# A change to a kernel

A Trainium2 kernel in Tile. Each change is traced through the code before it is run; then its result is given, and at the end why.

## The inputs

From the reference program:

~~~python
D_MODEL = 1024
BATCH = 1
SEQ = 512
DEPTH = 1
HEAD_DIM = 64
N_HEADS = D_MODEL // HEAD_DIM
DIL_HEADS = N_HEADS // 2
SB_HEADS = N_HEADS - DIL_HEADS
DIL_WIDTH = DIL_HEADS * HEAD_DIM
SB_WIDTH = SB_HEADS * HEAD_DIM
QKV_WIDTH = 3 * DIL_WIDTH + 3 * SB_WIDTH
DILATED_BRANCHES = ((128, 1), (512, 4), (2048, 16))
ROPE_DIM = HEAD_DIM // 4
ROPE_THETA = 500000.0
Q_BLOCK = 128
PEER_HEADS = 8
N_SUBKEYS = 128
N_EXPERTS = N_SUBKEYS * N_SUBKEYS
PEER_KEY_DIM = 256
PEER_TOPK = 16
TOKEN_BLOCK = 128
LN_EPS = 1e-5
DEEPNORM_ALPHA = (2.0 * DEPTH) ** 0.25
DEEPNORM_BETA = (8.0 * DEPTH) ** -0.25
kernel_name = "hybrid_dilated_stickbreak_peer_deepnorm"
_drawn_inputs = setup_inputs
def setup_inputs(seed: int = 0) -> dict:
    key = jax.random.key(seed)
    ks = jax.random.split(key, 12)
    f32 = jnp.float32
    x = jax.random.normal(ks[0], (BATCH, SEQ, D_MODEL), f32)
    col_scale = jnp.concatenate([
        jnp.ones((2 * DIL_WIDTH,), f32), jnp.full((DIL_WIDTH,), DEEPNORM_BETA, f32),
        jnp.ones((2 * SB_WIDTH,), f32), jnp.full((SB_WIDTH,), DEEPNORM_BETA, f32)])
    w_in = jax.random.normal(ks[1], (DEPTH, D_MODEL, QKV_WIDTH), f32) * (D_MODEL ** -0.5) * col_scale
    w_out = jax.random.normal(ks[2], (DEPTH, D_MODEL, D_MODEL), f32) * (D_MODEL ** -0.5) * DEEPNORM_BETA
    ln1_g = 1.0 + 0.02 * jax.random.normal(ks[3], (DEPTH, D_MODEL), f32)
    ln1_b = 0.02 * jax.random.normal(ks[4], (DEPTH, D_MODEL), f32)
    peer_wq = jax.random.normal(ks[5], (DEPTH, D_MODEL, PEER_HEADS * PEER_KEY_DIM), f32) * (D_MODEL ** -0.5)
    peer_sub_keys = jax.random.normal(ks[6], (DEPTH, PEER_HEADS, 2, N_SUBKEYS, PEER_KEY_DIM // 2), f32) \
        * ((PEER_KEY_DIM // 2) ** -0.5)
    peer_u = jax.random.normal(ks[7], (DEPTH, N_EXPERTS, D_MODEL), f32) * (D_MODEL ** -0.5)
    peer_v = jax.random.normal(ks[8], (DEPTH, N_EXPERTS, D_MODEL), f32) * DEEPNORM_BETA * (PEER_HEADS ** -0.5)
    ln2_g = 1.0 + 0.02 * jax.random.normal(ks[9], (DEPTH, D_MODEL), f32)
    ln2_b = 0.02 * jax.random.normal(ks[10], (DEPTH, D_MODEL), f32)
    return {"x": x, "w_in": w_in, "w_out": w_out, "ln1_g": ln1_g, "ln1_b": ln1_b,
            "peer_wq": peer_wq, "peer_sub_keys": peer_sub_keys, "peer_u": peer_u,
            "peer_v": peer_v, "ln2_g": ln2_g, "ln2_b": ln2_b}
def setup_inputs(seed=0):
    import zlib
    import numpy as np
    out = dict(_drawn_inputs(seed))
    spreads = {}
    factors = {}
    for name, (base, spread) in spreads.items():
        noise = np.random.default_rng([zlib.crc32(name.encode()), seed]).standard_normal(out[name].shape)
        drawn = base * np.exp(spread * noise) if base else spread * noise
        out[name] = __import__('jax').numpy.asarray(drawn.astype(out[name].dtype))
    for name, factor in factors.items():
        out[name] = (out[name] * factor).astype(out[name].dtype)
    return out
~~~

## The kernel

This version passes the check below. Parts that the changes do not touch are left out, as marked.

~~~python
from contextlib import ExitStack
from itertools import cycle
import numpy as np
import concourse.bass as bass
import concourse.tile as tile
from concourse import mybir
from concourse._compat import with_exitstack
F32 = mybir.dt.float32
F32R = mybir.dt.float32r
BF16 = mybir.dt.bfloat16
I32 = mybir.dt.int32
U32 = mybir.dt.uint32
AF = mybir.ActivationFunctionType
OP = mybir.AluOpType
AX = mybir.AxisListType
PSUM = bass.MemoryType.PSUM
P = 128
S = 512
D = 1024
KD = D // P
NT = S // P
HD = 64
NH = 8
PH = 8
TOPK = 16
NSEL = PH * TOPK
ALPHA = float(np.float32(2.0 ** 0.25))
# ... lines 28 to 30 left out
CUTS = [16, 8, 5, 4, 3, 2, 2, 2] + [1] * 8
OFFS = [sum(CUTS[:i]) for i in range(16)]
NCAND = sum(CUTS)
def make_consts():
    half = 8
    inv_freq = (np.float32(500000.0) ** (-np.arange(half, dtype=np.float32) * np.float32(2.0) / np.float32(16))).astype(np.float32)
    ang = np.arange(S, dtype=np.float32)[:, None] * inv_freq[None, :]
    c, s_ = np.cos(ang), np.sin(ang)
    cs = np.concatenate([c, c, -s_, s_], axis=1).astype(np.float32)
    cs = np.ascontiguousarray(cs.reshape(NT, P, 32).transpose(1, 0, 2))
# ... lines 41 to 43 left out
    for delta in range(NT - 1, -1, -1):
        d = delta * P + t - s
        mult = ((d >= 0) & (d <= 128)).astype(np.float64) + ((d >= 0) & (d % 4 == 0)) + ((d >= 0) & (d % 16 == 0))
        with np.errstate(divide="ignore"):
            blocks.append(np.where(mult > 0, -np.log(mult), -NEG))
    mask_a = np.concatenate(blocks, axis=1).astype(np.float32)
    mask_b = np.where(t < s, 0.0, NEG).astype(np.float32)
    tri = np.where(t >= s, -1.0, 0.0).astype(np.float32)
    offs = np.array(OFFS, np.float32)
    doff = np.diff(np.array([0] + OFFS, np.float32))
    iota = np.arange(16, dtype=np.float32)
    small = np.concatenate([offs, doff, iota, np.arange(P, dtype=np.float32)])
    small = np.ascontiguousarray(np.broadcast_to(small[None, :], (P, 48 + P)).astype(np.float32))
    return {"c_cs": cs, "c_maska": mask_a, "c_maskb": mask_b, "c_tri": tri, "c_small": small,
            "c_ident": np.eye(P, dtype=np.float32)}
PARTS = (0,), (1, 2, 3)
SPAN = slice(0, P), slice(P, S)
ND = S - 2 * P
GRP = 16
NG32 = ND // GRP
CG = 8
TG = 4
# ... lines 66 to 72 stand in the diff
GB1, GB2 = 5, 4
NG = 4 * P
GEND = P - 8
WBUF = 4
GST = 64
MAGIC = 12582912.0
PRE = 2 * P - 8
@with_exitstack
def build(ctx, nc, tc, a):
    def open_pool(stack, name, side, bufs=1, space=None):
        kw = {"space": space} if space is not None else {}
        return stack.enter_context(tc.tile_pool(name=name, bufs=bufs, side=side, **kw))
    const = open_pool(ctx, "const", "left")
    keep = open_pool(ctx, "keep", "left")
# ... lines 87 to 92 left out
    xsp = open_pool(rqs, "xsp", "right")
    wsp = open_pool(rqs, "wsp", "right")
    rq = open_pool(rqs, "rq", "right")
    wst = open_pool(ctx, "wst", "left", 2)
    qs = ExitStack()
    qkv = open_pool(qs, "qkv", "left")
    work = open_pool(qs, "work", "left", 2)
    qws = ExitStack()
    qw = open_pool(qws, "qw", "left")
    def high(pool, src, shape, nm, bufs=2):
        hi = pool.tile(shape, F32R, name=nm + "h", bufs=bufs)
        lo = pool.tile(shape, F32R, name=nm + "l", bufs=bufs)
        nc.scalar.activation(hi, src, AF.Copy)
        return hi, lo
    def low(src, parts):
        nc.vector.tensor_sub(parts[1], src, parts[0].bitcast(F32))
    def mm3(ps, ah, al, bh, bl, first, last, **kw):
        nc.tensor.matmul(ps, ah, bh, start=first, stop=False, **kw)
        nc.tensor.matmul(ps, ah, bl, start=False, stop=False, **kw)
        nc.tensor.matmul(ps, al, bh, start=False, stop=last, **kw)
    def wload(src, shape):
        w = wst.tile(shape, F32, name="w", bufs=WBUF)
        nc.sync.dma_start(w, src)
        parts = high(wsp, w, shape, "w")
        low(w, parts)
        return parts
    def bank(nm):
        return (ps_h if nm == "h" else ps_f).tile([P, 512], F32, name=nm, bufs={"h": 2, "mm": 3}.get(nm, 1))
    def half_stats(r, st, i):
        nc.vector.bn_stats(st[:, i], r[:, i * 512:(i + 1) * 512])
    def stats_tile():
        return keep.tile([P, 2, 6], F32, name="st", bufs=4)
    def stats(st):
        mv = keep.tile([P, 2], F32, name="mv", bufs=2)
        nc.vector.bn_aggr(mv, st.rearrange("p a b -> p (a b)"))
        w = keep.tile([P, 4], F32, name="lw", bufs=2)
        nc.vector.tensor_scalar_add(w[:, 0:1], mv[:, 1:2], EPS)
        nc.scalar.activation(w[:, 1:2], w[:, 0:1], AF.Ln)
        nc.scalar.activation(w[:, 2:3], w[:, 1:2], AF.Exp, scale=-0.5)
        nc.vector.tensor_mul(w[:, 3:4], w[:, 2:3], w[:, 2:3])
        nc.vector.tensor_mul(w[:, 3:4], w[:, 3:4], w[:, 0:1])
        nc.vector.tensor_scalar(w[:, 3:4], w[:, 3:4], -0.5, 1.5, op0=OP.mult, op1=OP.add)
        nc.vector.tensor_mul(w[:, 2:3], w[:, 2:3], w[:, 3:4])
        return mv, w[:, 2:3]
    def transpose4(src):
        tr = bank("tr").rearrange("p (j t) -> p j t", j=4)
        for j in range(4):
            nc.tensor.transpose(tr[:, j], src[:, j * P:(j + 1) * P], ident)
        return tr
    nc.scalar.preload_act_table_set("natural_log_exp_and_others")
    ones = const.tile([P, 1], F32, name="ones")
# ... lines 144 to 157 stand in the diff
    qA, qB = {}, {}
    v = qkv.tile([P, NT, D], F32, name="v")
    ident = const.tile([P, P], F32, name="c_ident")
# ... lines 161 to 181 stand in the diff
        t2 = qw.tile([P, NH, 16], F32, name="t2")
        nc.vector.tensor_mul(t1, q[:, :, 0:16], c_[:, :, 0:16].to_broadcast([P, NH, 16]))
        nc.vector.tensor_mul(t2[:, :, 0:8], q[:, :, 8:16], c_[:, :, 16:24].to_broadcast([P, NH, 8]))
        nc.vector.tensor_mul(t2[:, :, 8:16], q[:, :, 0:8], c_[:, :, 24:32].to_broadcast([P, NH, 8]))
        nc.vector.tensor_add(q[:, :, 0:16], t1, t2)
    def turn(q, dst):
        tr = bank("tr").rearrange("p (j t) -> p j t", j=4)
# ... lines 189 to 250 stand in the diff
        z = work.tile([P, NH], F32, name="z", bufs=3)
        rz = work.tile([P, NH], F32, name="rz", bufs=3)
        po = bank("h")
        for h in range(NH):
            rows = slice((h % 2) * 64, (h % 2) * 64 + 64)
            ps = bank(next(tags))
            nc.tensor.matmul(ps[:, :n], qA[tb > 0][rows, h // 2, max(tb - 1, 0) * P:max(tb, 1) * P], kA[rows, h // 2, :n], start=True, stop=True)
            s_ = work.tile([P, 512], F32, name="su", bufs=4)
            nc.vector.tensor_tensor_reduce(s_[:, :n], ps[:, :n], maska[:, (3 - tb) * P:], 1.0, 3.0e38,
                                           op0=OP.add, op1=OP.min, accum_out=nm[:, h:h + 1])
            nc.scalar.activation(s_[:, :n], s_[:, :n], AF.Exp, bias=nm[:, h:h + 1], scale=-1.0, accum_out=z[:, h:h + 1])
            tr = ps.rearrange("p (b t) -> p b t", b=4)
            for kb in range(tb + 1):
                nc.tensor.transpose(tr[:, kb], s_[:, kb * P:(kb + 1) * P], ident)
            pT = s_.rearrange("p (b t) -> p b t", b=4)
            nc.scalar.activation(pT[:, :tb + 1], tr[:, :tb + 1], AF.Copy)
            for kb in range(tb + 1):
                nc.tensor.matmul(po[:, h * HD:(h + 1) * HD], pT[:, kb], v[:, kb, h * HD:(h + 1) * HD], start=kb == 0, stop=kb == tb)
            yield
        o = work.tile([P, 512], F32, name="o", bufs=3)
        nc.vector.reciprocal(rz, z)
        nc.vector.tensor_mul(o.rearrange("p (h d) -> p h d", h=NH), po.rearrange("p (h d) -> p h d", h=NH), rz[:, :, None].to_broadcast([P, NH, HD]))
        done.append((o, tb, 0))
    def heads_b(tb, done):
        n = (tb + 1) * P
        po = bank("h")
        for h in range(NH):
            rows = slice((h % 2) * 64, (h % 2) * 64 + 64)
            ps = bank(next(tags)).rearrange("p (b t) -> p b t", b=4)
            for kb in range(tb + 1):
                nc.tensor.matmul(ps[:, kb], kB[rows, h // 2, kb * P:(kb + 1) * P], qB[tb > 0][rows, h // 2, max(tb - 1, 0) * P:max(tb, 1) * P],
                                 start=kb == 0, stop=False, skip_group_check=True)
            nc.tensor.matmul(ps[:, tb], identb, maskb, start=False, stop=True, skip_group_check=True)
            zf = ps.rearrange("p b t -> p (b t)")[:, :n]
            u = work.tile([P, 512], F32, name="su", bufs=4)
            nc.scalar.activation(u[:, :n], zf, AF.Abs)
            nc.scalar.activation(u[:, :n], u[:, :n], AF.Exp, scale=-1.0)
            nc.scalar.activation(u[:, :n], u[:, :n], AF.Ln, bias=ones)
            nc.vector.scalar_tensor_tensor(u[:, :n], zf, 0.0, u[:, :n], op0=OP.max, op1=OP.add)
# ... lines 290 to 294 left out
            for kb in range(tb + 1):
                nc.tensor.matmul(po[:, h * HD:(h + 1) * HD], at[:, kb], v[:, kb, 512 + h * HD:512 + (h + 1) * HD], start=kb == 0, stop=kb == tb)
            yield
        o = work.tile([P, 512], F32, name="o", bufs=3)
        nc.scalar.activation(o, po, AF.Copy)
        done.append((o, tb, 4))
    def xcol(tb, ks):
        return x1[:, ks] if tb == 1 else xf[:, ks, (tb - 2) * P:(tb - 1) * P]
    def place(done):
        for o, tb, k0 in done:
            tr = transpose4(o)
            if tb:
                nc.scalar.activation(xcol(tb, slice(k0, k0 + 4)), tr, AF.Copy)
                continue
            nc.scalar.activation(x0(slice(k0, k0 + 4)), tr, AF.Copy)
        done.clear()
    def attend_a(tb):
        done = []
        yield from heads_a(tb, done)
        place(done)
    def attend_b(tb):
        done = []
        yield from heads_b(tb, done)
        place(done)
    def x0(ks):
        return x0f[:, ks]
    def until(main, side, ratio):
        n = 0
        for _ in main:
            n += 1
            while n >= ratio:
                n -= ratio
                next(side, None)
    def chain(*steps):
        for s_ in steps:
            yield from s_
    def run(*steps):
        ratio = steps[-1] if isinstance(steps[-1], tuple) else (1,) * len(steps)
        for _ in mix(*steps[:len(ratio)], ratio):
            pass
    def mix(*steps):
        ratio = steps[-1]
        live = [(s_, r) for s_, r in zip(steps, ratio)]
        while live:
            for s_, r in list(live):
                for _ in range(r):
                    if next(s_, s_) is s_:
                        live.remove((s_, r))
                        break
                    yield
    def head(steps, n):
        for _ in range(n):
            if next(steps, steps) is steps:
                return
            yield
    sts = {}
    top, topi = {}, {}
    def add_out(tb, c, ps):
        sl = slice(c * 512, (c + 1) * 512)
        nc.vector.scalar_tensor_tensor(x2[:, tb, sl], x2[:, tb, sl], ALPHA, ps, op0=OP.mult, op1=OP.add)
# ... lines 355 to 357 left out
    def wraw(src, shape):
        w = wst.tile(shape, F32, name="w", bufs=WBUF)
        nc.sync.dma_start(w, src)
        return w
    def project_first():
        for c in range(2):
            ps = bank("h")
            for kq in range(4):
                w = wraw(a["w_out"][c, kq], [P, 2, 512])
                for k in range(2):
                    kk = 2 * kq + k
                    nc.tensor.matmul(ps, x0(kk), w[:, k], start=kk == 0, stop=kk == KD - 1)
                yield
            add_out(0, c, ps)
    wo, ln1 = {}, []
    def project_out(tb, tag):
        for c in range(2):
            ps = bank(tag)
            for kq in range(4):
                if tb == 1:
                    wo[c, kq] = wop.tile([P, 2, 512], F32, name=f"wo{c}{kq}")
                    nc.sync.dma_start(wo[c, kq], a["w_out"][c, kq])
                for k in range(2):
                    kk = 2 * kq + k
                    nc.tensor.matmul(ps, xcol(tb, kk), wo[c, kq][:, k], start=kk == 0, stop=kk == KD - 1)
                yield
            add_out(tb, c, ps)
    def normalize(tb):
        t = [] if tb == 0 else ln1
        if not t:
            for n in ("ln1_g", "ln1_b"):
                t.append(wst.tile([P, D], F32, name="w", bufs=WBUF) if tb == 0 else wop.tile([P, D], F32, name=n))
# ... lines 390 to 397 stand in the diff
            ks = slice(4 * g, 4 * g + 4)
            if tb:
                nc.scalar.activation(xcol(tb, ks), tr, AF.Copy)
            else:
                nc.scalar.activation(x0(ks), tr, AF.Copy)
        yield
    def topk16(tb, i, sc):
        s2 = rq.tile([P, P], F32, name="s2", bufs=3)
        nc.vector.max(top[tb][:, i, 0:8], sc)
        nc.vector.max_index(topi[tb][:, i, 0:8], top[tb][:, i, 0:8], sc)
        nc.vector.match_replace(s2, top[tb][:, i, 0:8], sc, FMIN)
        nc.vector.max(top[tb][:, i, 8:16], s2)
        nc.vector.max_index(topi[tb][:, i, 8:16], top[tb][:, i, 8:16], s2)
    def keys(c):
        skT = wst.tile([P, 2, P], F32, name="skT", bufs=2)
        nc.sync.dma_start(skT, a["skT"][:, 2 * c:2 * c + 2])
        return skT
    def tops(tbs):
        for tb in tbs:
            p = r1 if tb == 1 else rp
            top[tb] = p.tile([P, 16, 16], F32, name=f"top{tb}")
            topi[tb] = p.tile([P, 16, 16], U32, name=f"topi{tb}")
    def query_first():
        tops((0,))
        ws = [wraw(a["peer_wq"][:, 0, kh], [P, 4, 256]) for kh in range(2)]
        for c in range(8):
            skT = keys(c)
            sc = rq.tile([P, 3, P], F32, name="sc", bufs=2)
            for j in range(2):
                sl = slice(j * P, (j + 1) * P)
                ps = bank("h")[:, :P]
                for kk in range(KD):
                    nc.tensor.matmul(ps, ws[kk // 4][:, kk % 4, sl], x0(kk), start=kk == 0, stop=kk == KD - 1)
                qT = rq.tile([P, 3 * P], F32, name="qT", bufs=2)[:, :P]
                nc.scalar.activation(qT, ps, AF.Copy)
                psc = bank("ab"[j])[:, :P]
                nc.tensor.matmul(psc, qT, skT[:, j], start=True, stop=True)
                nc.scalar.activation(sc[:, j], psc, AF.Copy)
            if c < 7:
                ws = [wraw(a["peer_wq"][:, c + 1, kh], [P, 4, 256]) for kh in range(2)]
            for j in range(2):
                topk16(0, 2 * c + j, sc[:, j])
            yield
    def query_rest():
        tbs = PARTS[1]
        n = len(tbs) * P
        tops(tbs)
        def raw(c):
            ws = []
            for kh in range(2):
                ws.append(wq.tile([P, 4, 256], F32, name="wq", bufs=4))
# ... lines 449 to 451 left out
        for c in range(8):
            nxt = raw(c + 1) if c < 7 else None
            skT = keys(c)
            for j in range(2):
                sl = slice(j * P, (j + 1) * P)
                ps = bank("ab"[j])[:, :n]
                for kk in range(KD):
                    for cols, x_ in ((slice(0, P), x1), (slice(P, n), xf)):
                        nc.tensor.matmul(ps[:, cols], ws[kk // 4][:, kk % 4, sl], x_[:, kk], start=kk == 0 and x_ is x1, stop=kk == KD - 1, skip_group_check=True)
                qT = rq.tile([P, 3 * P], F32, name="qT", bufs=2)
                nc.scalar.activation(qT, ps, AF.Copy)
                psc = bank("mm")[:, :n]
                for t in range(len(tbs)):
                    sl = slice(t * P, (t + 1) * P)
                    nc.tensor.matmul(psc[:, sl], qT[:, sl], skT[:, j], start=True, stop=True)
                sc = rq.tile([P, 3, P], F32, name="sc", bufs=2)
                nc.scalar.activation(sc.rearrange("p t n -> p (t n)"), psc, AF.Copy)
                for t, tb in enumerate(tbs):
# ... lines 470 to 490 stand in the diff
            nc.vector.match_replace(c2, best[:, h, 0:8], cand[:, h], FMIN)
# ... lines 492 to 536 stand in the diff
            yield
            for w_ in (8, 4, 2):
                nc.vector.tensor_add(eq[:, :, :w_], eq[:, :, :w_], eq[:, :, w_:2 * w_])
# ... lines 540 to 546 stand in the diff
            nc.tensor.transpose(tr[:, j], s_, ident)
        s1 = rp.tile([P, P], BF16, name="s1", bufs=2)
        sg = rp.tile([P, 2, P], F32, name="sg", bufs=2)
        nc.scalar.activation(s1, tr[:, 0], AF.Copy)
        nc.scalar.activation(sg, tr[:, 1:3], AF.Copy)
        gate[tb] = s1, sg
# ... lines 553 to 574 stand in the diff
            if j == P - 1:
                nc.scalar.activation(hs, hs, AF.Gelu)
                nc.vector.tensor_mul(hs, hs, gate_)
                nc.vector.tensor_scalar_mul(x, x, ALPHA)
        elif j == 1:
            nc.vector.tensor_scalar_mul(yg[0], u, hs[:, j:j + 1])
        else:
            acc = (x, yg[0])[j % 2]
            nc.vector.scalar_tensor_tensor(acc, u, hs[:, j:j + 1], acc, op0=OP.mult, op1=OP.add)
        if kind and j == P - 1:
            nc.vector.tensor_add(x, x, yg[0])
    done = issued = 0
    limit = 0
    def gathers(n):
        nonlocal done, issued
        while done < n:
            ahead_ = GB1 + GB2 if g2 else GB1
            while issued < min(done + ahead_ - 1, limit):
                gus[issued] = gather(issued)
                issued += 1
# ... lines 595 to 601 stand in the diff
        return t
    maska = wcl("c_maska", [P, NT * P])
    tri = wcl("c_tri", [P, P])
    maskbf = work.tile([P, 512], F32, name="su", bufs=4)[:, :P]
# ... lines 606 to 611 stand in the diff
    nc.vector.memset(mones, -1.0)
    us, usp, gls, vs, vsp, acts, gts, gate = {}, {}, {}, {}, {}, {}, {}, {}
    steps = [(tb, t) for tb in (2, 3) for t in range(0, P, TG)]
    NS = len(steps)
    hot1, hot, hot2, gps, stages = {}, {}, {}, {}, {}
    def one_hot_b(s):
        if s < NS:
            tb, t = steps[s]
            hot1[s] = gb.tile([P, P, TG], BF16, name="o1b", bufs=GBUF)
            nc.vector.tensor_tensor(hot1[s], gate[tb][0][:, None, t:t + TG].to_broadcast([P, P, TG]), iob, op=OP.is_equal)
    def one_hot_2(s):
        if s < NS:
            tb, t = steps[s]
            hot2[s] = gb.tile([P, TG, P], F32, name="o2")
            nc.vector.tensor_tensor(hot2[s], gate[tb][1][:, 0, t:t + TG, None].to_broadcast([P, TG, P]),
                                    iota[:, None, :].to_broadcast([P, TG, P]), op=OP.is_equal)
    def gated(s):
        if s < NS:
# ... lines 630 to 632 left out
            for j in range(TG):
                nc.scalar.activation(hot[s][:, j], o1b[:, :, j], AF.Copy, scale=gate[tb][1][:, 1, t + j:t + j + 1])
    def g_mm(s):
        o1, o2 = hot.pop(s), hot2.pop(s)
        gps[s] = bank(("a", "b", "mm", "mm", "mm")[s % 5])
        for j in range(TG):
            nc.tensor.matmul(gps[s][:, j * P:(j + 1) * P], o2[:, j], o1[:, j], start=True, stop=True)
    def g_out(s):
# ... lines 641 to 643 left out
        nc.scalar.activation(stages[0][:, :, t0:t0 + TG], gps.pop(s).rearrange("p (j i) -> p i j", j=TG), AF.Copy)
# ... lines 645 to 647 left out
    def load_u(c):
        if c < P:
            us[c] = wst.tile([P, KD, P], F32, name="w", bufs=WBUF)
            nc.sync.dma_start(us[c], a["uT"][c])
    def gelu(c, ps):
        if c % 2 == 0:
            gls[c // 2] = up.tile([P, 2, ND], F32, name="gl", bufs=LEAD // 2 + 2)
        nc.scalar.activation(gls[c // 2][:, c % 2], ps[:, :ND], AF.Gelu)
    hps = {}
    def h_part(c, k0, k1):
        if k0 == 0:
            hps[c] = ps_h.tile([P, 512], F32, name="h", bufs=2)
        for k in range(k0, k1):
            nc.tensor.matmul(hps[c][:, :ND], us[c][:, k], xf[:, k], start=k == 0, stop=k == KD - 1)
        if k1 == KD:
            del us[c]
    def h_mm(c):
        if c < P:
            h_part(c, 0, KD)
            gelu(c, hps.pop(c))
    ahead = iter([(c, k) for c in range(LEAD) for k in range(KD)])
    def run_ahead(n):
        out = None
        for _ in range(n):
            nxt_ = next(ahead, None)
            if nxt_ is None:
                break
            c, k = nxt_
            if c == k == 0:
                for i in range(3):
                    load_u(i)
            if k == 0:
                load_u(c + 3)
                if c and c - 1 in hps:
                    out = c - 1
            h_part(c, k, k + 1)
        if out is not None:
            gelu(out, hps.pop(out))
    def whole_ahead():
        for _ in range(2):
# ... lines 688 to 703 stand in the diff
    g2.append(open_pool(ctx, "g2", "right"))
    yg.append(g2[0].tile([P, D], F32, name="yg"))
    r1 = open_pool(ctx, "r1", "right")
    rp = open_pool(rqs, "rp", "right")
    wqs = ExitStack()
    x1 = open_pool(wqs, "x1p", "right").tile([P, KD, P], F32, name="x1")
    wos = ExitStack()
    wop = open_pool(wos, "wop", "right")
    limit = 2 * P
    gs = gathers(2 * P)
    place(rest)
    tags = cycle(("a", "b", "mm", "mm"))
    run(attend_b(1), head(gs, 28), (1, 4))
    run(attend_b(2), chain(project_out(1, "mm"), normalize(1)), head(gs, 32), (1, 1, 4))
    run(attend_b(3), chain(project_out(2, "mm"), normalize(2)), head(gs, 32), (1, 1, 4))
    run(project_out(3, "mm"), head(gs, 16), (1, 2))
    run(normalize(3))
# ... lines 721 to 723 left out
    rq = open_pool(wqs, "rq", "right")
    wq = open_pool(wqs, "wq", "right")
    until(query_rest(), mix(whole_ahead(), head(gs, 46), (1, 10)), 0.4)
# ... lines 727 to 730 left out
    rq = open_pool(rqs, "rq", "right")
    gb = open_pool(rqs, "gb", "right", 2)
    iob = gb.tile([P, P, TG], BF16, name="iob", bufs=1)
    nc.vector.tensor_copy(iob, iota[:, :, None].to_broadcast([P, P, TG]))
# ... lines 735 to 743 left out
    with tc.manual_schedule():
        for i, _ in enumerate(route_steps(2)):
            if i % 3 == 0:
                run_ahead(KD)
# ... lines 748 to 751 left out
        third = route_steps(3)
        for s in range(NS):
# ... lines 754 to 756 left out
            if next(third, third) is third or s > NS - GSTEP:
                for _ in head(gs, 1):
# ... lines 759 to 766 left out
        rq = open_pool(ctx, "rq", "right")
# ... lines 768 to 771 left out
        def split_v(c, part=3):
            if c < P:
                if part & 1:
                    k = c % 3 if c >= P - 9 else 0
                    if k:
                        pool, nm, n = ((gat, "g", GB1), (g2[0], "g2", GB2))[k - 1]
                        vsp[c] = [pool.tile([P, D], F32R, name=nm, bufs=n) for _ in range(2)]
                    else:
                        vsp[c] = [vp.tile([P, D], F32R, name="v" + s_, bufs=3) for s_ in "hl"]
                    nc.scalar.activation(vsp[c][0], vs[c], AF.Copy)
                if part & 2:
                    low(vs.pop(c), vsp[c])
        for c, k in ahead:
            if k == 0:
                load_u(c + 3)
            h_part(c, k, KD)
            if c - 1 in hps:
                gelu(c - 1, hps.pop(c - 1))
            for _ in range(KD - 1 - k):
                next(ahead)
            for _ in head(gs, 3):
                pass
        gelu(LEAD - 1, hps.pop(LEAD - 1))
        late = route_steps(1)
        for _ in head(late, 15):
# ... lines 797 to 801 left out
        def act_prep(c, n, part=3):
            if part & 1:
# ... lines 804 to 807 left out
                if c >= P - 12:
                    ah, al = (up.tile([P, 2, ND], F32R, name="gl", bufs=LEAD // 2 + 2) for _ in range(2))
# ... lines 810 to 812 left out
                nc.scalar.activation(ah, gl, AF.Copy)
# ... lines 814 to 819 left out
        def y_mm(t, c, halves=(0, 1)):
# ... lines 821 to 823 left out
            for n, (s_, w_) in enumerate(terms):
# ... lines 825 to 827 left out
        def final(tb):
# ... lines 829 to 841 left out
            mv, rs = stats(st)
# ... lines 843 to 878 left out
        for c in range(P - KT):
# ... lines 880 to 898 left out
            if c == P - LEAD:
# ... lines 900 to 902 left out
                for n in ("ln2_g", "ln2_b"):
                    ln2.append(wst.tile([P, D], F32, name="w", bufs=WBUF))
# ... lines 905 to 924 left out
        "w_in": np.stack([by_tile(f["w_in"].reshape(D, 6, 512)[:, g], g) for g in (1, 2, 0, 4, 5, 3)]),
# ... lines 926 to 947 left out
~~~

## The check

Each version is built for the chip and then run in the instruction-level simulator with its race detector on. The run must end, and the outputs must be finite and agree with the reference within bounds. A version can fail by a data race, a semaphore race, a deadlock, NaN or inf, wrong values, a read of memory that it has not written, or a refusal by the build. The simulator fills memory that was never written with NaN and refuses most reads of bytes that still belong to an earlier tile. Tile gives a tile its slot at its first write; tiles of one tag take their slots in the order in which the code first writes them, while other ready work may be reordered; a deadlock over slots is found when the kernel is built.

## Change 1, to the kernel above

~~~diff
--- before.py
+++ after.py
@@ -66,7 +66,8 @@
 LEAD = 30
 KT = 6
 MIXB = (2, 1, 2)
-PRE0 = 40
+PRE0 = 56
+PRE1 = 7
 HSTEP = 2
 GSTEP = 24
 GBUF = 3
@@ -144,14 +145,13 @@
     nc.vector.memset(ones, 1.0)
     x2 = keep.tile([P, NT, D], F32, name="x2")
     gate0 = keep.tile([P, NSEL], F32, name="gate0")
-    eidx = keep.tile([P, NSEL], I32, name="eidx")
+    eidx = [[keep.tile([P, NSEL // 2], I32, name=f"eidx{t}{e}") for e in range(2)] for t in range(2)]
     hg = keep.tile([P, NSEL], F32, name="hg")
     gate1 = keep.tile([P, NSEL], F32, name="gate1")
-    eidx1 = keep.tile([P, NSEL], I32, name="eidx1")
     hg1 = keep.tile([P, NSEL], F32, name="hg1")
     gd = tc.dram_tile([P, P // CG, NG32 - 1, CG, GRP], F32, name="gd")
-    xh = xsp.tile([P, KD, S], F32R, name="x2h")
-    xl = xsp.tile([P, KD, S], F32R, name="x2l")
+    xh = xsp.tile([P, KD, S - P], F32R, name="x2h")
+    xl = xsp.tile([P, KD, S - P], F32R, name="x2l")
     x0f = xsp.tile([P, KD, P], F32, name="x0f")
     kA = qkv.tile([P, 4, S], F32, name="kA")
     kB = qkv.tile([P, 4, S], F32, name="kB")
@@ -161,21 +161,13 @@
     cs = const.tile([P, NT, 32], F32, name="c_cs")
     small = const.tile([P, 48 + P], F32, name="c_small")
     iota = small[:, 48:]
+    smallb = const.tile([P, 48], BF16, name="smallb")
     def xs(tb, k):
-        sl = slice(tb * P, (tb + 1) * P)
+        sl = slice((tb - 1) * P, tb * P)
         return xh[:, k, sl], xl[:, k, sl]
-    def xm(pair, k):
-        return xh[:, k, SPAN[pair]], xl[:, k, SPAN[pair]]
-    def um(ps, n):
-        return ps.rearrange("p (b t) -> p b t", b=n)
-    def load_x(pair, k):
-        t = qw.tile([P, 3 * P], F32, name="xt", bufs=2)[:, :P * len(PARTS[pair])]
-        nc.sync.dma_start(t, a["xT"][:, k, SPAN[pair]])
-        return t
-    def split_x(pair, k, t):
-        h, l = xm(pair, k)
-        nc.scalar.activation(h, t, AF.Copy)
-        nc.vector.tensor_sub(l, t, h.bitcast(F32))
+    def split_x(k, t):
+        nc.scalar.activation(xh[:, k], t, AF.Copy)
+        nc.vector.tensor_sub(xl[:, k], t, xh[:, k].bitcast(F32))
     def rotary(q, tb):
         c_ = cs[:, tb, None, :]
         t1 = qw.tile([P, NH, 16], F32, name="t1")
@@ -189,62 +181,79 @@
         for j in range(4):
             nc.tensor.transpose(tr[:, j], q[:, 2 * j:2 * j + 2].rearrange("p h d -> p (h d)"), ident)
         nc.scalar.activation(dst, tr, AF.Copy)
-    def project_in(pair):
-        tbs = PARTS[pair]
-        n = len(tbs)
-        for g, (kind, dst, scale) in enumerate((("rot", kA, 1.0), ("tok", 0, 1.0), ("rot", qA, -0.125), ("t", kB, 1.0),
-                                                ("tok", 512, 1.0), ("t", qB, 0.125))):
-            if isinstance(dst, dict):
-                dst[pair] = qkv.tile([P, 4, n * P], F32, name=f"q{'AB'[dst is qB]}{pair}")
-                dst = dst[pair]
-            elif kind != "tok":
-                dst = dst[:, :, SPAN[pair]]
-            pst = None if kind == "t" and pair else [bank("mm") for _ in range(n)]
+    GROUPS = ("rot", kA, 1.0), ("tok", 0, 1.0), ("rot", qA, -0.125), ("t", kB, 1.0), ("tok", 512, 1.0), ("t", qB, 0.125)
+    def target(g, pair):
+        dst = GROUPS[g][1]
+        if isinstance(dst, dict):
+            dst[pair] = qkv.tile([P, 4, len(PARTS[pair]) * P], F32, name=f"q{'AB'[dst is qB]}{pair}")
+            return dst[pair]
+        return dst if isinstance(dst, int) else dst[:, :, SPAN[pair]]
+    def place_tok(tb, kind, dst, scale, ps):
+        if kind == "tok":
+            nc.scalar.activation(v[:, tb, dst:dst + 512], ps, AF.Copy)
+            return
+        q = qw.tile([P, NH, HD], F32, name="q", bufs=2)
+        nc.scalar.activation(q.rearrange("p h d -> p (h d)"), ps, AF.Copy, scale=scale)
+        if kind == "rot":
+            rotary(q, tb)
+        turn(q, dst)
+    def project_block0():
+        for g, (kind, _, scale) in enumerate(GROUPS):
+            dst = target(g, 0)
+            ps = bank("mm")
             wd, kn = (256, 4) if kind == "t" else (512, 2)
             for i in range(4):
                 ch, kq = (i // 2, i % 2) if kind == "t" else (0, i)
+                w = wst.tile([P, kn, wd], F32, name="w", bufs=WBUF)
                 src = a["w_in"][g, i].rearrange("p (k c) -> p k c", k=kn)
+                if g == i == 0:
+                    for k in range(2):
+                        (nc.scalar, nc.sync)[k].dma_start(w[:, k], src[:, k])
+                        (nc.sync, nc.scalar)[k].dma_start(x0f[:, 2 * k:2 * k + 2], a["xT"][:, 2 * k:2 * k + 2, :P])
+                    nc.scalar.dma_start(x0f[:, 4:], a["xT"][:, 4:, :P])
+                else:
+                    nc.sync.dma_start(w, src)
+                for k in range(kn):
+                    kk = kn * kq + k
+                    nc.tensor.matmul(ps[:, ch * wd:(ch + 1) * wd], x0f[:, kk], w[:, k], start=kk == 0, stop=kk == KD - 1)
+                yield
+            if g == 0:
+                for t, n_ in ((ident, "c_ident"), (cs, "c_cs"), (small, "c_small")):
+                    nc.gpsimd.dma_start(t, a[n_])
+            place_tok(0, kind, dst, scale, ps)
+    def project_in():
+        tbs = PARTS[1]
+        n = len(tbs)
+        for g, (kind, _, scale) in enumerate(GROUPS):
+            dst = target(g, 1)
+            pst = None if kind == "t" else [bank("mm") for _ in range(n)]
+            wd, kn = (256, 4) if kind == "t" else (512, 2)
+            for i in range(4):
+                ch, kq = (i // 2, i % 2) if kind == "t" else (0, i)
                 if g == 0:
-                    w = wst.tile([P, 2, 512], F32, name="w", bufs=WBUF)
-                    wh, wl = (wsp.tile([P, 2, 512], F32R, name=n_, bufs=2) for n_ in ("wh", "wl"))
-                    xt = []
                     for k in range(2):
-                        (nc.scalar if pair == 0 else nc.sync).dma_start(w[:, k], src[:, k])
-                        xt.append(load_x(pair, 2 * kq + k))
-                    for k in range(2):
-                        nc.scalar.activation(wh[:, k], w[:, k], AF.Copy)
-                        split_x(pair, 2 * kq + k, xt[k])
-                        low(w[:, k], (wh[:, k], wl[:, k]))
-                else:
-                    wh, wl = wload(src, [P, kn, wd])
-                if kind == "t" and pair and kq == 0:
+                        t = qw.tile([P, 3 * P], F32, name="xt", bufs=2)
+                        nc.sync.dma_start(t, a["xT"][:, 2 * kq + k, P:])
+                        split_x(2 * kq + k, t)
+                wh, wl = wload(a["w_in"][g, i].rearrange("p (k c) -> p k c", k=kn), [P, kn, wd])
+                if kind == "t" and kq == 0:
                     pst = [bank("mm") for _ in range(2)]
                 for k in range(kn):
                     kk = kn * kq + k
-                    if kind == "t" and pair:
+                    if kind == "t":
                         for j in range(2):
                             sl = slice(j * P, (j + 1) * P)
-                            mm3(pst[j][:, :n * P], wh[:, k, sl], wl[:, k, sl], *xm(pair, kk), kk == 0, kk == KD - 1)
+                            mm3(pst[j][:, :n * P], wh[:, k, sl], wl[:, k, sl], xh[:, kk], xl[:, kk], kk == 0, kk == KD - 1)
                     else:
                         for t in range(n):
-                            mm3(pst[t][:, ch * wd:(ch + 1) * wd], *xs(tbs[t], kk), wh[:, k], wl[:, k], kk == 0, kk == KD - 1)
-                if kind == "t" and pair and kq == 1:
+                            mm3(pst[t], *xs(tbs[t], kk), wh[:, k], wl[:, k], kk == 0, kk == KD - 1)
+                if kind == "t" and kq == 1:
                     for j in range(2):
                         nc.scalar.activation(dst[:, 2 * ch + j], pst[j][:, :n * P], AF.Copy, scale=scale)
                 yield
-            if pair == 0 and g == 0:
-                for t, n_ in ((ident, "c_ident"), (cs, "c_cs"), (small, "c_small")):
-                    nc.gpsimd.dma_start(t, a[n_])
-            if kind == "tok":
+            if kind != "t":
                 for t in range(n):
-                    nc.scalar.activation(v[:, tbs[t], dst:dst + 512], pst[t], AF.Copy)
-            elif kind == "rot" or pair == 0:
-                for t in range(n):
-                    q = qw.tile([P, NH, HD], F32, name="q", bufs=2)
-                    nc.scalar.activation(q.rearrange("p h d -> p (h d)"), pst[t], AF.Copy, scale=scale)
-                    if kind == "rot":
-                        rotary(q, tbs[t])
-                    turn(q, dst[:, :, t * P:(t + 1) * P])
+                    place_tok(tbs[t], kind, dst if kind == "tok" else dst[:, :, t * P:(t + 1) * P], scale, pst[t])
     def heads_a(tb, done):
         n = (tb + 1) * P
         nm = work.tile([P, NH], F32, name="nm", bufs=3)
@@ -390,8 +399,10 @@
                 nc.sync.dma_start(t[-1], a[n].to_broadcast([P, D]))
         r = x2[:, tb]
         mv, rs = stats(sts[tb])
-        nc.vector.scalar_tensor_tensor(r, r, mv[:, 0:1], t[0], op0=OP.subtract, op1=OP.mult)
-        nc.vector.scalar_tensor_tensor(r, r, rs, t[1], op0=OP.mult, op1=OP.add)
+        for g in range(2):
+            sl = slice(g * 512, (g + 1) * 512)
+            nc.vector.scalar_tensor_tensor(r[:, sl], r[:, sl], mv[:, 0:1], t[0][:, sl], op0=OP.subtract, op1=OP.mult)
+            nc.vector.scalar_tensor_tensor(r[:, sl], r[:, sl], rs, t[1][:, sl], op0=OP.mult, op1=OP.add)
         yield
         for g in range(2):
             tr = transpose4(r[:, g * 512:(g + 1) * 512])
@@ -470,21 +481,26 @@
                     topk16(tb, 2 * c + j, sc[:, t])
                 yield
             ws = nxt
-    def route_steps(tb):
-        tv = top[tb].rearrange("p (h c) k -> p h c k", c=2)
-        topf = rq.tile([P, 8, 2, 16], F32, name="topf", bufs=1)
-        nc.vector.tensor_copy(topf.rearrange("p h c k -> p (h c k)"), topi[tb].rearrange("p i k -> p (i k)"))
-        topb = rq.tile([P, PH, 16], BF16, name="topb", bufs=1)
+    def route_steps(tb, h0=0, n=PH):
+        hs = slice(h0, h0 + n)
+        ks = slice(h0 * 16, (h0 + n) * 16)
+        NK = n * 16
+        def rt(shape, nm, dt=F32):
+            return rq.tile(shape, dt, name=nm, bufs=1)
+        tv = top[tb].rearrange("p (h c) k -> p h c k", c=2)[:, hs]
+        topf = rt([P, n, 2, 16], "topf")
+        nc.vector.tensor_copy(topf.rearrange("p h c k -> p (h c k)"), topi[tb][:, 2 * h0:2 * (h0 + n)].rearrange("p i k -> p (i k)"))
+        topb = rt([P, n, 16], "topb", BF16)
         nc.vector.tensor_copy(topb, topf[:, :, 1])
-        cand = rq.tile([P, PH, NCAND], F32, name="cand", bufs=1)
+        cand = rt([P, n, NCAND], "cand")
         for i in range(8):
             c = CUTS[i]
-            nc.vector.tensor_add(cand[:, :, OFFS[i]:OFFS[i] + c], tv[:, :, 1, 0:c], tv[:, :, 0, i:i + 1].to_broadcast([P, PH, c]))
-        nc.vector.tensor_add(cand[:, :, OFFS[8]:NCAND], tv[:, :, 0, 8:16], tv[:, :, 1, 0:1].to_broadcast([P, PH, 8]))
+            nc.vector.tensor_add(cand[:, :, OFFS[i]:OFFS[i] + c], tv[:, :, 1, 0:c], tv[:, :, 0, i:i + 1].to_broadcast([P, n, c]))
+        nc.vector.tensor_add(cand[:, :, OFFS[8]:NCAND], tv[:, :, 0, 8:16], tv[:, :, 1, 0:1].to_broadcast([P, n, 8]))
         yield
-        best = rq.tile([P, PH, 16], F32, name="best", bufs=1)
-        posu = rq.tile([P, PH, 16], U32, name="posu", bufs=1)
-        for h in range(PH):
+        best = rt([P, n, 16], "best")
+        posu = rt([P, n, 16], "posu", U32)
+        for h in range(n):
             c2 = rq.tile([P, NCAND], F32, name="c2", bufs=2)
             nc.vector.max(best[:, h, 0:8], cand[:, h])
             nc.vector.max_index(posu[:, h, 0:8], best[:, h, 0:8], cand[:, h])
@@ -492,45 +508,50 @@
             nc.vector.max(best[:, h, 8:16], c2)
             nc.vector.max_index(posu[:, h, 8:16], best[:, h, 8:16], c2)
             yield
-        gt_ = (gate0, gate1)[tb].rearrange("p (h k) -> p h k", h=PH) if tb < 2 else rq.tile([P, PH, 16], F32, name="gate", bufs=1)
-        nc.vector.tensor_sub(gt_, best, best[:, :, 0:1].to_broadcast([P, PH, 16]))
+        gt_ = (gate0, gate1)[tb][:, ks].rearrange("p (h k) -> p h k", h=n) if tb < 2 else rt([P, n, 16], "gate")
+        nc.vector.tensor_sub(gt_, best, best[:, :, 0:1].to_broadcast([P, n, 16]))
         nc.scalar.activation(gt_, gt_, AF.Exp)
-        pos = rq.tile([P, NSEL], F32, name="pos", bufs=1)
+        pos = rt([P, NK], "pos")
         nc.vector.tensor_copy(pos, posu.rearrange("p h k -> p (h k)"))
-        t64 = rq.tile([P, PH, 16], F32, name="t64", bufs=1)
+        posb = rt([P, NK], "posb", BF16)
+        nc.vector.tensor_copy(posb, pos)
+        t64 = rt([P, n, 16], "t64")
         nc.vector.tensor_scalar_mul(t64, topf[:, :, 0], 64.0)
-        d0 = rq.tile([P, PH, 16], F32, name="d0", bufs=1)
+        d0 = rt([P, n, 16], "d0")
         nc.vector.tensor_copy(d0[:, :, 0:1], t64[:, :, 0:1])
         nc.vector.tensor_sub(d0[:, :, 1:16], t64[:, :, 1:16], t64[:, :, 0:15])
-        nc.vector.tensor_add(d0, d0, small[:, None, 16:32].to_broadcast([P, PH, 16]))
-        H2, HS = PH // 2, NSEL // 2
+        nc.vector.tensor_add(d0, d0, small[:, None, 16:32].to_broadcast([P, n, 16]))
         yield
+        i1 = rt([P, NK], "i1")
+        i2 = rt([P, NK], "i2")
+        bo = rt([P, NK], "bo")
+        bob = rt([P, NK], "posb", BF16)
+        H2 = PH // 2
+        HS = H2 * 16
         big = [P, H2, 16, 16]
-        i1 = rq.tile([P, NSEL], F32, name="i1", bufs=1)
-        i2 = rq.tile([P, NSEL], F32, name="i2", bufs=1)
-        bo = rq.tile([P, NSEL], F32, name="bo", bufs=1)
-        for e in range(2):
+        for e in range(n // H2):
             sl = slice(e * HS, (e + 1) * HS)
+            geb = rt([P, HS, 16], "eq", BF16)
+            nc.vector.tensor_tensor(geb, posb[:, sl, None].to_broadcast([P, HS, 16]), smallb[:, None, 0:16].to_broadcast([P, HS, 16]), op=OP.is_ge)
+            yield
             ge = (rq if tb else wst).tile([P, HS, 16], F32, name="w", bufs=1 if tb else WBUF)
-            gev = ge.rearrange("p (h k) j -> p h k j", h=H2)
-            nc.vector.tensor_tensor(ge, pos[:, sl, None].to_broadcast([P, HS, 16]), small[:, None, 0:16].to_broadcast([P, HS, 16]), op=OP.is_ge)
-            yield
-            nc.vector.tensor_mul(gev, gev, d0[:, e * H2:(e + 1) * H2, None, :].to_broadcast(big))
+            nc.vector.tensor_mul(ge.rearrange("p (h k) j -> p h k j", h=H2), geb.rearrange("p (h k) j -> p h k j", h=H2),
+                                 d0[:, e * H2:(e + 1) * H2, None, :].to_broadcast(big))
             yield
             nc.vector.reduce_sum(bo[:, sl], ge, axis=AX.X)
             yield
-        gz = rq.tile([P, PH], F32, name="gz", bufs=1)
+        gz = rt([P, n], "gz")
         nc.vector.reduce_sum(gz, gt_, axis=AX.X)
         nc.vector.reciprocal(gz, gz)
-        nc.vector.tensor_mul(gt_, gt_, gz[:, :, None].to_broadcast([P, PH, 16]))
+        nc.vector.tensor_mul(gt_, gt_, gz[:, :, None].to_broadcast([P, n, 16]))
         nc.vector.tensor_sub(bo, bo, pos)
         nc.vector.tensor_scalar(i1, bo, 1.0 / 64.0, MAGIC, op0=OP.mult, op1=OP.add)
         nc.vector.tensor_scalar(i1, i1, MAGIC, None, op0=OP.subtract)
-        nc.vector.scalar_tensor_tensor(bo, i1, 64.0, bo, op0=OP.mult, op1=OP.subtract)
-        for e in range(2):
+        nc.vector.scalar_tensor_tensor(bob, i1, 64.0, bo, op0=OP.mult, op1=OP.subtract)
+        for e in range(n // H2):
             sl = slice(e * HS, (e + 1) * HS)
-            eq = rq.tile([P, HS, 16], BF16, name="eq", bufs=1)
-            nc.vector.tensor_tensor(eq, bo[:, sl, None].to_broadcast([P, HS, 16]), small[:, None, 32:48].to_broadcast([P, HS, 16]), op=OP.is_equal)
+            eq = rt([P, HS, 16], "eq", BF16)
+            nc.vector.tensor_tensor(eq, bob[:, sl, None].to_broadcast([P, HS, 16]), smallb[:, None, 32:48].to_broadcast([P, HS, 16]), op=OP.is_equal)
             yield
             eqv = eq.rearrange("p (h k) j -> p h k j", h=H2)
             nc.vector.tensor_mul(eqv, eqv, topb[:, e * H2:(e + 1) * H2, None, :].to_broadcast(big))
@@ -540,7 +561,9 @@
             nc.vector.tensor_add(i2[:, sl], eq[:, :, 0], eq[:, :, 1])
             yield
         if tb < 2:
-            nc.vector.scalar_tensor_tensor((eidx, eidx1)[tb], i1, float(P), i2, op0=OP.mult, op1=OP.add)
+            for e in range(h0 // H2, (h0 + n) // H2):
+                sl = slice(e * HS - h0 * 16, (e + 1) * HS - h0 * 16)
+                nc.vector.scalar_tensor_tensor(eidx[tb][e], i1[:, sl], float(P), i2[:, sl], op0=OP.mult, op1=OP.add)
             return
         tr = bank("tr").rearrange("p (j t) -> p j t", j=4)
         for j, s_ in enumerate((i1, i2, gt_.rearrange("p h k -> p (h k)"))):
@@ -553,22 +576,21 @@
         yield
     def load_x2():
         for tb in range(NT):
-            for _ in range(4):
-                yield
             nc.sync.dma_start(x2[:, tb], a["x"][tb * P:(tb + 1) * P])
+            yield
     gus = {}
     yg = []
     g2 = []
-    sets = (eidx, gate0, hg), (eidx1, gate1, hg1)
+    sets = (gate0, hg), (gate1, hg1)
     def gather(n):
         tb, kind, j = n // (2 * P), n // P % 2, n % P
         u = gat.tile([P, D], F32, name="g", bufs=GB1) if not g2 or n % (GB1 + GB2) < GB1 else g2[0].tile([P, D], F32, name="g2", bufs=GB2)
         nc.gpsimd.indirect_dma_start(out=u, out_offset=None, in_=a["peer_v" if kind else "peer_u"],
-                                     in_offset=bass.IndirectOffsetOnAxis(ap=sets[tb][0][:, j:j + 1], axis=0))
+                                     in_offset=bass.IndirectOffsetOnAxis(ap=eidx[tb][j // 64][:, j % 64:j % 64 + 1], axis=0))
         return u
     def gather_use(n, u):
         tb, kind, j = n // (2 * P), n // P % 2, n % P
-        _, gate_, hs = sets[tb]
+        gate_, hs = sets[tb]
         x = x2[:, tb]
         if kind == 0:
             nc.vector.scalar_tensor_tensor(u, u, 1.0, x, op0=OP.mult, op1=OP.mult, accum_out=hs[:, j:j + 1])
@@ -595,7 +617,7 @@
             gather_use(done, gus.pop(done))
             done += 1
             yield
-    run(project_in(0), load_x2())
+    run(project_block0())
     def wcl(name, shape):
         t = work.tile(shape, F32, name=name, bufs=1)
         nc.gpsimd.dma_start(t, a[name])
@@ -606,6 +628,7 @@
     nc.gpsimd.dma_start(maskbf, a["c_maskb"])
     identb = work.tile([P, P], BF16, name="identb", bufs=1)
     nc.vector.tensor_copy(identb, ident)
+    nc.vector.tensor_copy(smallb, small[:, :48])
     maskb = work.tile([P, P], BF16, name="maskb", bufs=1)
     nc.vector.tensor_copy(maskb, maskbf)
     mones = work.tile([P, P], F32, name="mones", bufs=1)
@@ -688,16 +711,20 @@
             run_ahead(KD)
             yield
     tags = cycle("ab")
-    proj = project_in(1)
-    run(attend_a(0))
+    proj = project_in()
+    run(attend_a(0), load_x2())
     until(attend_b(0), proj, 4)
     run(project_first())
     until(normalize(0), proj, 1)
-    until(query_first(), proj, 8)
-    until(route_steps(0), proj, 3)
+    first = query_first()
+    until(head(first, 4), proj, 5)
+    until(mix(first, route_steps(0, 0, 4), (1, 4)), proj, 9)
     rest = []
     limit = PRE0
-    run(gathers(PRE0), proj, chain(*(heads_a(tb, rest) for tb in (1, 2, 3))), MIXB)
+    early = gathers(PRE0)
+    until(mix(route_steps(0, 4, 4), head(early, PRE1), (2, 1)), proj, 3)
+    run(head(early, 4), head(proj, 2), (2, 1))
+    run(early, proj, chain(*(heads_a(tb, rest) for tb in (1, 2, 3))), MIXB)
     qws.close()
     rqs.close()
     xf = open_pool(ctx, "xfp", "right").tile([P, KD, 2 * P], F32, name="xf")
~~~

### Trace

1. Hunks in order.
- `PRE0` 40→56, new `PRE1 = 7`.
- `eidx`/`eidx1` [P,128] become four `keep` tiles [P,64]; `xh`/`xl` shrink to 384 columns.
- New `smallb` (bf16, [P,48]); `xs` is rebased by one block; `xm`, `um` and `load_x` go.
- `project_in(0)` becomes `project_block0`, which multiplies fp32 `x0f` by fp32 `w`; `project_in()` handles blocks 1 to 3.
- `normalize` works in halves.
- `route_steps(tb, h0, n)` takes head ranges, with tags `posb` and `eq` each used twice.
- `load_x2` yields once per block; `sets` loses its index; `gather` picks `eidx[tb][j // 64]`.
- The driver splits routing and mixes early gathers and `proj`.

2. Block 0 operands. Who writes `x0f` before the first matmul? At g=i=0, k=0 loads `x0f[:, 0:2]`, k=1 loads `x0f[:, 2:4]`, and the third DMA loads `x0f[:, 4:]`: all eight k-planes. `w[:, 0]` and `w[:, 1]` are both loaded. For kind "t", kn=4 and kq=i%2 give kk 0..7 for each ch; otherwise kn=2 and kq=i give 0..7. The matmul form fp32 by fp32 equals that of `project_first`. The output is token-major [128,512].

3. PSUM in block 0, kind "t". The columns of ch 0 finish (kk=7 at i=1) before ch 1 starts at i=2. The Trainium skill's PSUM page says that the start flag clears bits over the bank but not data, so the finished half survives, and both halves are read only in `place_tok`. The groups are never open together.

4. Targets of block 0. `target(0,0)` is `kA[:, :, 0:128]`, [P,4,128], matching `tr`. `target(2,0)` makes `qA[0]`, [P,4,128]. "tok" returns an int and fills `v[:, 0, dst:dst+512]`. `cs` and `ident` are written by gpsimd DMAs traced after the g=0 matmuls and before the first `place_tok`. `x0f` is next written by `place` for `attend_a(0)`, after every block 0 reader; `project_in` does not read it. That overwrite is an ordinary tracked write after read.

5. `project_in`. Block tb=1 maps to columns 0:128 and tb=3 to 256:384, inside 384. At g=0, i=0 k-planes 0 and 1 are split, at i=3 planes 6 and 7, each before its `mm3`. The xT slice `P:` is 384 wide, as `xt` is. For "t", `xh[:, kk]` is [P,384] into `[:, :384]`. For pair 1, `dst` is [P,4,384], and t=2 takes 256:384. PSUM "mm" holds three banks for rot/tok and two at a time for "t"; `project_block0` runs before it, and the other users of "mm" run in later phases. Between, attention takes a/b/h/tr and `query_first` takes h/a/b.

6. Does `heads_a(1)` read `qA[1]`, `kA` or `v` before they are written in trace order? The tail of g=2 runs on the 13th `next(proj)`.
- `attend_b(0)`: 8 printed yields at ratio 4, 2 calls (lines 290 to 294 are unseen; a further yield could only add calls).
- `normalize(0)`: 2 yields at ratio 1, total 4.
- `head(first, 4)` at ratio 5: 0 calls.
- Mix: `first` has 4 yields left. `route_steps` with n=4 yields 1+4+1+3+3=12. Sum 16 at ratio 9: 1 call, total 5.
- The second route gives 12, plus `head(early, 7)` 7: 19 at ratio 3, 6 calls, total 11.
- `head(proj, 2)`: total 13.

The final `run` calls `proj` once more before `heads_a`, making 14. Groups 0, 1 and 2 are complete, so `qA[1]` exists and columns 128:512 of `kA` and `v[:, 1:4, 0:512]` are written. Group 3 is not needed by `heads_a`.

7. Is `top[0]` ready for the first half route? Heads 0..3 use rows 0..7, that is 2c+j for c=0..3. `head(first, 4)` resumes `query_first` four times, and `topk16` precedes each yield. The second half uses rows 8..15; the mix ends only when `first` is exhausted, so c=7 is done.

8. Index arithmetic, n=4, h0=4: `ks`=64:128, `NK`=64, `range(n // H2)`={0}, `d0[:, 0:4]`, `topb[:, 0:4]`. At the end e=1 and sl=slice(0,64), into `eidx[0][1]`. With h0=0, e=0 and slice(0,64). With n=8, e=0,1 give 0:64 and 64:128. All of `i1`, `i2` and `bo` is covered.

9. Is bf16 exact? Positions run 0..49 and offsets up to 49, all integers below 256. `bob` = 64·i1 − bo = pos − offset, in 0..15; the subtraction is computed in fp32 before rounding. The comparison with `smallb[:, 32:48]` (0..15) stays exact. `geb` is 0/1 and is multiplied by fp32 `d0` into fp32 `ge`; the sum is fp32. VectorE converts stream elements to fp32, so a bf16 and an fp32 input raise no value problem. `smallb` is copied from `small` before any route.

10. Tag reuse. `bob` takes the single `posb` slot only at its first write, after both `geb` comparisons have read `posb`; `bob` does not need `posb` as input. `geb` is consumed by the multiply before the next `eq` tile is written. No cycle appears, including in program order under `manual_schedule`. The n=4 and n=8 shapes of one tag live in different openings of `rq`, and a tag is sized to its maximum anyway.

11. Tag "w", four slots. In the mix, `query_first` holds two prefetched `ws`, `ge` (4 KiB, in `wst` for tb=0) holds one, and a `proj` load holds one that is released within its step: four at most. When new `ws` are loaded, the old pair's matmuls are already traced. No slot waits on a later instruction.

12. Early gathers. During `PRE1` they reach done=6 with issued<10, so j<64 and only `eidx[0][0]`, already written. Is a gather of `eidx[0][1]` ever early? `limit`=56 bars it. At the end done=issued=56, so nothing is in flight when `g2` opens. From n=56, n%9=2,3,4 use "g" and 5..8 use "g2"; a window of eight never exceeds 5+4. `yg` is first needed at n=129. `x2[:, 0]` is already normalized, and `gate0` is needed only at j=127.

13. Later gather totals. 56+28+32+32+16=164, then +46=210, against 194 before. The printed `limit = 2 * P` and `gathers(2 * P)` cap this at 256, and `head` tolerates exhaustion. Lines 727 to 730, parts of 735 to 766, and 797 to 801 are among those left out, so any use there of `limit` or `PRE` is not visible.

14. `load_x2` runs beside `attend_a(0)`; its four DMAs precede `add_out(0)`. `normalize` halves cover 0:512 and 512:1024 with the same statistics. For space, `xh`/`xl` free 8 KiB early; later growth is `posb` 256 bytes and `smallb` 96 bytes. The total cannot be formed.

15. Weighing. No certain fault has appeared. The riskiest new access is the `heads_a(1)` read of `qA[1]`/`kA`; `run(head(early, 4), head(proj, 2), (2, 1))` closes it by bringing the count to 13. What is left is unseen use of changed names, of the gather limit, and a few hundred bytes of space. A pass is expected.

Verdict before the run: it passes the check (chance of passing: 82 in 100).

### Result

The version passed the check. It also gave the right result on a Trainium2 chip.

## Why change 1 passed

A near version read memory that it had not written, or went out of bounds:

~~~text
RuntimeError: Attempt to read data for sbuf tensor qA1_1416 (id: 261) accessed memory that's uninitialized
~~~

From that version to this one:

~~~diff
--- before.py
+++ after.py
@@ -723,5 +723,6 @@
     limit = PRE0
     early = gathers(PRE0)
-    until(mix(route_steps(0, 4, 4), head(early, PRE1), (2, 1)), proj, 6)
+    until(mix(route_steps(0, 4, 4), head(early, PRE1), (2, 1)), proj, 3)
+    run(head(early, 4), head(proj, 2), (2, 1))
     run(early, proj, chain(*(heads_a(tb, rest) for tb in (1, 2, 3))), MIXB)
     qws.close()
~~~

The easiest break is the driver's trace order. `heads_a(1)` reads `qA[1]`, which only the tail of group 2 in `project_in` fills through `turn`. Each group yields four times, so that tail runs on the 13th `next(proj)`.

By the printed code, the calls before the final `run` are:
- 2 from `attend_b(0)` (8 printed yields, ratio 4)
- 2 from `normalize(0)`
- 0 from `head(first, 4)`
- 1 from the 16-yield mix at ratio 9
- 6 from the 19-yield mix at ratio 3
- 2 from `run(head(early, 4), head(proj, 2), (2, 1))`

That makes 13. `MIXB` then advances `proj` once more before `heads_a`, so the first read comes after 14 calls.

The near version had ratio 6 and no extra `run`: 2+2+0+1+3 = 8, then 9 in the final `run`. The ninth call executes `target(2, 1)`, which only makes the tile; the write was four calls away. The simulator's message names `qA1_1416` as uninitialized, which is that tile. The deciding rule comes from the message and the check: a read traced before any write of its tile finds bytes that are unwritten or still belong to an earlier tile. This version passed in the simulator and, separately, gave the right result on the chip.

The trace in hindsight. Step 6 decided it: it reached 13 calls, then 14 at the first read, and the near version's message confirms that this was the fragile place.

Step 12 has one false count: "they reach done=6 with issued<10". Seven calls leave `done` at 7, and the seventh issues up to `min(6 + 4, 56)`, so `issued` is 10, by the printed loop. Indices 0 to 9 still lie in `eidx[0][0]`, so the conclusion stands.

Step 13 counts 46 gathers beside `query_rest`, which is too many. `query_rest` yields 16 times, so at ratio 0.4 `until` advances the side at most 40 times, and two of those steps are `whole_ahead`'s. At most 38 gathers run there, which gives at most 202 in place of 210, and 186 in place of 194 before the change. Both stay below 256, so nothing else in the trace depends on it.

Step 6 allowed for unseen lines in `heads_b`, which could only add calls. Step 13 left the hidden uses of the gather limit open and step 14 could form no space total; the pass settles both for this version.

To carry over. When a change retunes how hand-interleaved generators are advanced, count the calls to the producer up to the one that writes each tile, and compare with the calls made before the consumer's first read. Creating the tile is not writing it.
